# A change to a kernel

A Trainium2 kernel in Tile for eight cores. Each change is traced through the code before it is run; then its result is given, and at the end why.

## The inputs

From the reference program:

~~~python
D_MODEL = 1024
BATCH = 1
SEQ = 512
DEPTH = 1
N_META = 16
D_CONV_GRP = D_MODEL
CONV_WIDTH = 3
CONV_HEADS = 8
SSD_HEADS = 16
SSD_HEAD_DIM = 64
D_SSD = SSD_HEADS * SSD_HEAD_DIM
SSD_GROUPS = 4
D_STATE = 128
SSD_CONV = 4
CHUNK = 128
D_MIX = D_CONV_GRP + D_SSD
SSD_XBC = D_SSD + 2 * SSD_GROUPS * D_STATE
D_IN_PROJ = 3 * D_CONV_GRP + D_SSD + SSD_XBC + SSD_HEADS
N_EXPERTS = 32
TOP_K = 4
D_FF = D_MODEL
SWIGLU_ALPHA = 1.702
SWIGLU_LIMIT = 7.0
MOE_BLOCK = 128
EPS = 1e-5
kernel_name = "hymba_conv_ssd_moe_layer"
_drawn_inputs = setup_float32
def setup_float32(seed: int = 0) -> dict:
    key = jax.random.key(0)
    ks = jax.random.split(key, 24)
    f32 = jnp.float32
    nrm = lambda k, shp, s: jax.random.normal(k, shp, f32) * s
    dt = jnp.exp(jax.random.uniform(ks[9], (DEPTH, SSD_HEADS), f32)
                 * (jnp.log(0.1) - jnp.log(0.001)) + jnp.log(0.001))
    return {
        "x": nrm(ks[0], (BATCH, SEQ, D_MODEL), 1.0),
        "meta_tokens": nrm(ks[1], (N_META, D_MODEL), 1.0),
        "norm_mix_w": 1.0 + nrm(ks[2], (DEPTH, D_MODEL), 0.02),
        "w_in": nrm(ks[3], (DEPTH, D_MODEL, D_IN_PROJ), D_MODEL ** -0.5),
        "conv_short_w": nrm(ks[4], (DEPTH, CONV_WIDTH, D_CONV_GRP), CONV_WIDTH ** -0.5),
        "conv_norm_w": 1.0 + nrm(ks[5], (DEPTH, D_CONV_GRP), 0.02),
        "ssd_conv_w": nrm(ks[6], (DEPTH, SSD_CONV, SSD_XBC), SSD_CONV ** -0.5),
        "ssd_conv_b": nrm(ks[7], (DEPTH, SSD_XBC), 0.01),
        "ssd_dt_bias": dt + jnp.log(-jnp.expm1(-dt)),
        "ssd_a_log": jnp.log(jax.random.uniform(ks[8], (DEPTH, SSD_HEADS), f32, 1.0, 16.0)),
        "ssd_d": 1.0 + nrm(ks[10], (DEPTH, SSD_HEADS), 0.1),
        "ssd_norm_w": 1.0 + nrm(ks[11], (DEPTH, D_SSD), 0.02),
        "w_out": nrm(ks[12], (DEPTH, D_MIX, D_MODEL), D_MIX ** -0.5),
        "norm_ffn_w": 1.0 + nrm(ks[13], (DEPTH, D_MODEL), 0.02),
        "router_w": nrm(ks[14], (DEPTH, D_MODEL, N_EXPERTS), D_MODEL ** -0.5),
        "router_b": nrm(ks[15], (DEPTH, N_EXPERTS), 0.01),
        "w_gate_up": nrm(ks[16], (DEPTH, N_EXPERTS, D_MODEL, 2 * D_FF), D_MODEL ** -0.5),
        "b_gate_up": nrm(ks[17], (DEPTH, N_EXPERTS, 2 * D_FF), 0.01),
        "w_down": nrm(ks[18], (DEPTH, N_EXPERTS, D_FF, D_MODEL), D_FF ** -0.5),
        "b_down": nrm(ks[19], (DEPTH, N_EXPERTS, D_MODEL), 0.01),
        "norm_final_w": 1.0 + nrm(ks[20], (D_MODEL,), 0.02),
    }
def setup_float32(seed=0):
    import zlib
    import numpy as np
    out = dict(_drawn_inputs(seed))
    spreads = {}
    factors = {'b_gate_up': 8.0, 'b_down': 8.0, 'norm_final_w': 2.946}
    for name, (base, spread) in spreads.items():
        noise = np.random.default_rng([zlib.crc32(name.encode()), seed]).standard_normal(out[name].shape)
        drawn = base * np.exp(spread * noise) if base else spread * noise
        out[name] = __import__('jax').numpy.asarray(drawn.astype(out[name].dtype))
    for name, factor in factors.items():
        out[name] = (out[name] * factor).astype(out[name].dtype)
    return out
def setup_inputs():
    return {k: jnp.asarray(v).astype(jnp.bfloat16) for k, v in setup_float32(0).items()}
~~~

## The kernel

This version passes the check below. Parts that the changes do not touch are left out, as marked.

~~~python
from contextlib import ExitStack
from concourse import mybir
import concourse.bass as bass
ALL = ("core_a", "core_b", "hbm")
AF = mybir.ActivationFunctionType
OP = mybir.AluOpType
BF = mybir.dt.bfloat16
F32 = mybir.dt.float32
FH = mybir.dt.float16
AX = mybir.AxisListType
ET = mybir.EngineType
EPS = 1e-5
C = 128
NSLOT = 8
DEPTH = 3
LNEXP = "natural_log_exp_and_others"
SILU = "silu_and_others"
DBG = {}
def input_shard_spec():
    return {
        "w_gate_up": (None, ALL, None, None),
        "w_down": (None, ALL, None, None),
        "b_gate_up": (None, ALL, None),
        "b_down": (None, ALL, None),
        "conv_short_w": (None, None, ALL),
        "conv_norm_w": (None, ALL),
        "ssd_norm_w": (None, ALL),
        "ssd_dt_bias": (None, ALL),
        "ssd_a_log": (None, ALL),
        "ssd_d": (None, ALL),
    }
def kernel(tc, ins, outs):
    nc = tc.nc
    out = outs[0]
    V, A, T, G, SP = nc.vector, nc.scalar, nc.tensor, nc.gpsimd, nc.sync
    GROUPS = [list(range(8))]
    pid = nc.partition_id()
    grp = pid // 2
    def dbg(name, ap):
        if name in DBG:
            d = nc.dram_tensor("dbg_" + name, list(ap.shape), ap.dtype)
            SP.dma_start(out=d[tuple(slice(None) for _ in ap.shape)], in_=ap)
    def dep(a, b, why):
        tc.add_manual_dep(a.ins, b.ins.name,
                          mybir.DependencyInfo(mybir.DependencyClass.Sync, mybir.DependencyReason.DATA), reason=why)
    def after(a, b):
        tc.add_manual_dep(a.ins, b.ins.name,
                          mybir.DependencyInfo(mybir.DependencyClass.NoSync, mybir.DependencyReason.DATA), reason="order")
    def gather_all(dst, src, stream):
        with tc.collective(replica_groups=GROUPS, shared_outs=[dst], sems=1, stream=stream) as cc:
            inc = cc.remote_dma_broadcast_einops(dst, src, remote_sem=cc.sems[0], repeat="R p f -> S p R f")
            cc.wait_inc(cc.sems[0], inc, acquire=[dst])
# ... lines 53 to 56 left out
    ):
        order.enter_context(tc.manual_schedule(engines={ET.Activation, ET.PE, ET.DVE}))
        hpay = [kp.tile([128, 2, 194], BF, name=f"hpay{i}") for i in range(2)]
        vb = kp.tile([128, 104], F32, name="vb")
        h16s = [kp.tile([128, 2, 128], FH, name=f"h16{i}") for i in range(2)]
        rbt = kp.tile([128, 32], BF, name="rbt")
        epsc = kp.tile([128, 1], F32, name="epsc")
        onec = kp.tile([128, 1], F32, name="onec")
        ones = kp.tile([128, 128], BF, name="ones")
        ident = kp.tile([128, 128], BF, name="ident")
        Us = kp.tile([128, 128], BF, name="Us")
        iota1 = kp.tile([128, C], BF, name="iota1")
# ... lines 69 to 72 left out
        ):
            A.preload_act_table_set(LNEXP)
            X = wp.tile([128, 8192], BF, name="xslot", tag="w")
            W = wp.tile([128, 8192], BF, name="winslot", tag="w")
            xt = X[:, 0:4096].rearrange("p (t d) -> p t d", t=4)
            xn = X[:, 4096:8192].bitcast(FH).rearrange("p (t d) -> p t d", t=4)
            xm = mp.tile([16, 2, 1024], BF, name="xm", tag="acc")
            id16 = mp.tile([128, 128], FH, name="id16")
            rowsA = mp.tile([32, 128], BF, name="rowsA")
            rowsB = mp.tile([104, 128], BF, name="rowsB")
# ... lines 83 to 93 left out
            def wload_in(i, nme):
                win[nme] = W[:, 1024 * i:1024 * i + 1024].rearrange("p (k e) -> p k e", k=8)
                SP.dma_start(out=win[nme], in_=w3[:, :, bass.ds(offs[nme], 128)])
# ... lines 97 to 109 left out
            V.tensor_copy(id16[:], ident[:])
            V.memset(epsc[:], EPS)
            V.memset(onec[:], 1.0)
            dtb = mp.tile([128, 2], BF, name="dtb")
            G.dma_start(out=dtb[:], in_=ins["ssd_dt_bias"][0].partition_broadcast(128))
            alog = mp.tile([128, 2], BF, name="alog")
# ... lines 116 to 120 left out
            dcb = mp.tile([128, 1], BF, name="dcb")
            for h in range(2):
                G.dma_start(out=dcb[64 * h:64 * h + 64, :], in_=ins["ssd_d"][0, h:h + 1].partition_broadcast(64))
            U = mp.tile([128, 128], BF, name="U")
            G.affine_select(out=U[:], in_=ones[:], compare_op=OP.is_ge, fill=0.0, base=0,
                            pattern=[[1, 128]], channel_multiplier=-1)
            Ls = mp.tile([128, 128], BF, name="Ls")
            G.affine_select(out=Ls[:], in_=ones[:], compare_op=OP.is_gt, fill=0.0, base=0,
                            pattern=[[-1, 128]], channel_multiplier=1)
            zb = mp.tile([128, 256], BF, name="zb")
            G.memset(zb[:], 0.0)
            NEG = mp.tile([128, 2, 128], BF, name="NEG")
            G.affine_select(out=NEG[:], in_=zb[:].rearrange("p (h l) -> p h l", h=2), compare_op=OP.is_ge,
                            fill=-1e30, base=0, pattern=[[0, 2], [1, 128]], channel_multiplier=-1)
            wo = mp.tile([128, 16, 128], BF, name="wo")
            last_in = SP.dma_start(out=wo[:], in_=ins["w_out"][0].rearrange("(k p) e -> p k e", p=128)[:, :, bass.ds(pid * 128, 128)])
            xcol = mp.tile([128, 4, 128], BF, name="xcol")
            G.tensor_copy(xcol[:], xt[:, :, bass.ds(pid * 128, 128)])
            rwc = mp.tile([128, 32], BF, name="rwc")
            G.dma_start(out=rwc[:], in_=ins["router_w"][0, bass.ds(pid * 128, 128), :])
            wnb = mp.tile([128, 128], BF, name="wnb")
# ... lines 142 to 149 left out
            wfin = kp.tile([64, 1024], BF, name="wfin")
            G.dma_start(out=wfin[:], in_=ins["norm_final_w"][:].partition_broadcast(64))
            wt = {}
            prev = []
            hold = {}
            def wload(e, part):
                w = wp.tile([128, 8192], BF, name=f"w{e}_{part}", tag="w")
                w3_ = w[:].rearrange("p (k f) -> p k f", k=8)
                if part < 2:
                    src = ins["w_gate_up"][0, e].rearrange("(k p) f -> p k f", p=128)[:, :, 1024 * part:1024 * part + 1024]
                else:
                    src = ins["w_down"][0, e].rearrange("(k p) f -> p k f", p=128)
                for c in range(4):
# ... lines 163 to 170 left out
            def wnext(n):
                for _ in range(n):
                    wload(*pieces.pop(0))
            wnext(3)
            va = mp.tile([128, 32], F32, name="va")
            diag = mp.tile([128, 15, 128], BF, name="diag")
            nT = mp.tile([128, 8, 528], FH, name="nT", tag="nT")
            uT = {q: mp.tile([128, 531], FH, name="u_" + q) for q in ("B", "C", "xs")}
            sT = {q: mp.tile([128, 528], FH, name="s_" + q) for q in ("B", "C", "xs")}
            for q in uT:
                V.memset(uT[q][:, 0:3], 0.0)
            cxs = mp.tile([128, 528], FH, name="cxs", tag="cxs")
            uc = mp.tile([128, 530], FH, name="uc")
            V.memset(uc[:, 0:2], 0.0)
            cbs = mp.tile([128, 512], FH, name="cbs")
            zs = mp.tile([128, 512], FH, name="zs")
            pva = pm.tile([128, 32], BF, name="pva", tag="tr")
            T.transpose(pva[:, 0:8], rowsA[0:8, :], ident[0:8, 0:8])
            V.tensor_copy(va[:, 0:8], pva[:, 0:8])
            warm = pm.tile([128, 512], F32, name="warm", tag="py", bufs=1)
            for i in range(22):
                T.matmul(warm[:, 0:128], ones[:], ones[:], start=True, stop=True)
            ss = mp.tile([128, 5], F32, name="ss")
            rs = mp.tile([128, 5], F32, name="rs")
            tiles = [(1, xt[:, 0], xn[:, 0], 128, 16), (0, xm[:, 0], xm[:, 1].bitcast(FH), 16, 0)] + \
                    [(t + 1, xt[:, t], xn[:, t], 128, 16 + 128 * t) for t in range(1, 4)]
            def xsq(j):
                i, x_, xn_, P, off = tiles[j]
                A.activation(out=xn_, in_=x_, func=AF.Square, accum_out=ss[:P, i:i + 1])
            def xrs(j):
                i, x_, xn_, P, off = tiles[j]
                A.activation(out=rs[:P, i:i + 1], in_=ss[:P, i:i + 1], func=AF.Ln, scale=1.0 / 1024, bias=epsc[:P])
                A.activation(out=rs[:P, i:i + 1], in_=rs[:P, i:i + 1], func=AF.Exp, scale=-0.5)
            def xsc(j):
                i, x_, xn_, P, off = tiles[j]
                V.tensor_scalar(out=xn_, in0=x_, scalar1=rs[:P, i:i + 1], scalar2=None, op0=OP.mult)
            def xtr(j):
                i, x_, xn_, P, off = tiles[j]
                pt = pm.tile([128, 8, 128], FH, name="pt", tag="tr")
                for k in range(8):
                    T.transpose(pt[:, k, 0:P], xn_[:, 128 * k:128 * k + 128], id16[:P, :P])
                V.tensor_tensor(out=nT[:, :, off:off + P], in0=pt[:, :, 0:P],
                                in1=va[:, 0:8].unsqueeze(2).to_broadcast([128, 8, P]), op=OP.mult)
            halves = [(0, 272), (272, 528)]
            def proj(nme, lo, hi):
                ps = pm.tile([128, 512], F32, name="ps_" + nme, tag="pj")
                for k in range(8):
                    T.matmul(ps[:, 0:hi - lo], win[nme][:, k], nT[:, k, lo:hi], start=(k == 0), stop=(k == 7))
                return ps
            def uproj(nme, i, eng):
                lo, hi = halves[i]
                ps = proj(nme, lo, hi)
                if eng is A:
                    A.copy(uT[nme][:, 3 + lo:3 + hi], ps[:, 0:hi - lo])
                else:
                    V.tensor_copy(uT[nme][:, 3 + lo:3 + hi], ps[:, 0:hi - lo])
            QI = {"xs": 0, "B": 1, "C": 2}
            def conv(nme, i):
                lo, hi = halves[i]
                q = QI[nme]
                ps = pm.tile([128, 512], F32, name="pc_" + nme, tag="pj")
                for k in range(4):
                    T.matmul(ps[:, 0:hi - lo], diag[:, 4 * q + k], uT[nme][:, lo + k:hi + k], start=(k == 0), stop=(k == 3))
                A.activation(out=sT[nme][:, lo:hi], in_=ps[:, 0:hi - lo], func=AF.Silu, bias=va[:, 20 + q:21 + q])
            def zproj(i):
                lo, hi = halves[i]
                ps = proj("z", lo, hi)
                l2 = max(lo, 16)
                A.activation(out=zs[:, l2 - 16:hi - 16], in_=ps[:, l2 - lo:hi - lo], func=AF.Silu)
            pdt = pm.tile([128, 5, 2], F32, name="pdt", tag="pd", bufs=1)
            def dtproj(js):
                for j in js:
                    i, x_, xn_, P, off = tiles[j]
                    for k in range(8):
                        T.matmul(pdt[:P, i, :], nT[:, k, off:off + P], wdt[:, k, :], start=(k == 0), stop=(k == 7))
# ... lines 246 to 270 left out
            dtr = mp.tile([128, 5, 2], F32, name="dtr")
            V.memset(dtr[:], 0.0)
            V.tensor_tensor(out=dtr[:, 1:5], in0=pdt[:, 1:5], in1=dtb[:].unsqueeze(1).to_broadcast([128, 4, 2]), op=OP.add)
            V.tensor_tensor(out=dtr[:16, 0], in0=pdt[:16, 0], in1=dtb[:16], op=OP.add)
            dta = mp.tile([128, 5, 2], F32, name="dta")
            V.scalar_tensor_tensor(out=dta[:], in0=dtr[:], scalar=-1.0, in1=dtr[:], op0=OP.mult, op1=OP.min)
            aexp = mp.tile([128, 2], F32, name="aexp")
            A.activation(out=aexp[:], in_=alog[:], func=AF.Exp)
            A.activation(out=dta[:], in_=dta[:], func=AF.Exp)
            A.activation(out=dta[:], in_=dta[:], func=AF.Ln, bias=onec[:])
            dt1 = mp.tile([128, 5, 2], F32, name="dt1")
            V.scalar_tensor_tensor(out=dt1[:], in0=dtr[:], scalar=0.0, in1=dta[:], op0=OP.max, op1=OP.add)
            dt = mp.tile([128, 5, 2], F32, name="dt")
            V.memset(dt[:], 0.0)
            V.tensor_copy(dt[:, 1:5], dt1[:, 1:5])
            V.tensor_copy(dt[:16, 0], dt1[:16, 0])
            da = mp.tile([128, 5, 2], F32, name="da")
            V.scalar_tensor_tensor(out=da[:], in0=dt[:], scalar=-1.0, in1=aexp[:].unsqueeze(1).to_broadcast([128, 5, 2]),
                                   op0=OP.mult, op1=OP.mult)
            dah = mp.tile([128, 5, 2], BF, name="dah")
            V.tensor_copy(dah[:], da[:])
            dal = mp.tile([128, 5, 2], BF, name="dal")
            V.tensor_tensor(out=dal[:], in0=da[:], in1=dah[:], op=OP.subtract)
            pva2 = pm.tile([128, 32], BF, name="pva2", tag="tr")
            T.transpose(pva2[:], rowsA[:], ident[0:32, 0:32])
            V.tensor_copy(va[:, 8:32], pva2[:, 8:32])
            for q in range(3):
                for k in range(4):
                    i = 4 * q + k
                    V.tensor_scalar(out=diag[:, i], in0=ident[:], scalar1=va[:, 8 + i:9 + i], scalar2=None, op0=OP.mult)
            uproj("xs", 1, V)
            A.preload_act_table_set(SILU)
            conv("xs", 0)
            uproj("B", 1, V)
# ... lines 305 to 307 left out
            pcol = pm.tile([128, 2, 10], F32, name="pcol", tag="pd", bufs=1)
# ... lines 309 to 316 left out
            dabh = mp.tile([128, 8, 128], BF, name="dabh", tag="d1")
            V.tensor_copy(dabh[:], dah[:, 1:5].rearrange("p c h -> p (c h)").unsqueeze(2).to_broadcast([128, 8, 128]))
            dabl = mp.tile([128, 8, 128], BF, name="dabl", tag="d2")
            V.tensor_copy(dabl[:], dal[:, 1:5].rearrange("p c h -> p (c h)").unsqueeze(2).to_broadcast([128, 8, 128]))
            nacs = mp.tile([128, 10], F32, name="nacs")
            V.tensor_scalar(out=nacs[:], in0=pcol[:, 0], scalar1=-1.0, scalar2=None, op0=OP.mult)
            zproj(0)
            zproj(1)
            A.preload_act_table_set(LNEXP)
            dte = mp.tile([128, 5, 2], F32, name="dte")
            A.activation(out=dte[:].rearrange("p c h -> p (c h)"), in_=pcol[:, 1], func=AF.Exp)
            last_dte = V.tensor_tensor(out=dte[:], in0=dte[:], in1=dt[:], op=OP.mult)
            eab = kp.tile([128, 4, 2, 2, 128], FH, name="eab", tag="hall0")
            order.close()
            def decays(c):
                pab = pm.tile([128, 2, 2, 128], F32, name="pab", tag="sm")
# ... lines 333 to 336 left out
                for h in range(2):
# ... lines 338 to 340 left out
                    T.matmul(pab[:, 1, h], ident[:], NEG[:, h], start=False, stop=True)
                A.activation(out=eab[:, c - 1, 0], in_=pab[:, 0], func=AF.Exp)
                for h in range(2):
                    A.activation(out=eab[:, c - 1, 1, h], in_=pab[:, 1, h], func=AF.Exp, bias=nacs[:, 2 * c + h:2 * c + h + 1])
            for i in range(12, 15):
                V.tensor_scalar(out=diag[:, i], in0=ident[:], scalar1=va[:, 11 + i:12 + i], scalar2=None, op0=OP.mult)
            dcf = mp.tile([128, 1], F32, name="dcf")
            after(V.tensor_copy(dcf[:], dcb[:]), last_dte)
            py = pm.tile([128, 512], F32, name="py", tag="py", bufs=1)
            st = mp.tile([128, 128], F32, name="st")
            yspw = [mp.tile([128, 130], F32, name=f"ysp{i}") for i in range(2)]
            ysp = [w_[:].bitcast(FH) for w_ in yspw]
            ysw = mp.tile([128, 2, 8, 130], F32, name="ysall")
            ysall = ysw[:].bitcast(FH)
            ycp = mp.tile([128, 512], FH, name="ycp")
            yc0all = kp.tile([128, 8, 256], FH, name="yc0all", tag="hall1")
            stb_box = [None]
            def chunk(c):
                lo, P = (0, 16) if c == 0 else (16 + 128 * (c - 1), 128)
                stb = stb_box[0]
                ptx = pm.tile([128, 2, 128], FH, name="ptx", tag="tr")
                T.transpose(ptx[:P, 0], sT["xs"][:, lo:lo + P], id16[:])
                px3 = ptx[:P, 0].rearrange("s (h p) -> s h p", h=2)
                if c < 4:
                    xdd = sp_.tile([128, 2, 64], FH, name="xdd")
                    bsb = sp_.tile([128, 128], FH, name="bsb")
# ... lines 367 to 369 left out
                    pst = pm.tile([128, 128], F32, name="pst", tag="sm")
                    T.matmul(pst[:], bsb[:P], xdd[:P].rearrange("s h p -> s (h p)"), start=True, stop=True)
                if c > 0:
                    xdt = sp_.tile([128, 2, 64], FH, name="xdt")
                    V.tensor_tensor(out=xdt[:P], in0=px3, in1=dt[:P, c].unsqueeze(2).to_broadcast([P, 2, 64]), op=OP.mult)
                    pcb = pm.tile([128, 128], F32, name="pcb", tag="sm")
                    T.matmul(pcb[:], sT["B"][:, lo:lo + 128], sT["C"][:, lo:lo + 128], start=True, stop=True)
                    M = sp_.tile([128, 2, 128], FH, name="M")
                    V.tensor_tensor(out=M[:], in0=eab[:, c - 1, 1], in1=pcb[:].unsqueeze(1).to_broadcast([128, 2, 128]), op=OP.mult)
                    Cs = sp_.tile([128, 2, 128], FH, name="Cs")
# ... lines 380 to 385 left out
                if c < 4:
                    stb = sp_.tile([128, 128], FH, name="stb")
                    if c == 0:
                        V.tensor_copy(st[:], pst[:])
                    else:
                        for h in range(2):
                            s_ = slice(64 * h, 64 * h + 64)
                            V.scalar_tensor_tensor(out=st[:, s_], in0=st[:, s_], scalar=eab[:, c - 1, 0, h, 127:128], in1=pst[:, s_],
                                                   op0=OP.mult, op1=OP.add)
                    V.tensor_copy(stb[:], st[:])
                    stb_box[0] = stb
            def gated(i):
                lo = 256 * i
                y2 = mp.tile([128, 256], F32, name=f"y2_{i}", tag="d1")
                V.scalar_tensor_tensor(out=y2[:], in0=sT["xs"][:, 16 + lo:272 + lo], scalar=dcf[:], in1=py[:, lo:lo + 256], op0=OP.mult, op1=OP.add)
                yz = sp_.tile([128, 256], FH, name="yz")
                V.tensor_tensor(out=yz[:], in0=y2[:], in1=zs[:, lo:lo + 256], op=OP.mult)
                V.tensor_scalar(out=ysp[i][:, 0:256], in0=yz[:], scalar1=va[:, 27:28], scalar2=None, op0=OP.mult)
                sq = sp_.tile([128, 256], BF, name="sq")
                A.activation(out=sq[:], in_=yz[:], func=AF.Square)
                psq = pm.tile([128, 2], F32, name="psq", tag="sm")
                for t in range(2):
# ... lines 408 to 411 left out
            def cproj(i):
                lo, hi = halves[i]
                ps = proj("cx", lo, hi)
                A.copy(cxs[:, lo:hi], ps[:, 0:hi - lo])
                ps = proj("cc", lo, hi)
                V.tensor_tensor(out=uc[:, 2 + lo:2 + hi], in0=ps[:, 0:hi - lo], in1=cxs[:, lo:hi], op=OP.mult)
                ps = proj("cb", lo, hi)
                l2 = max(lo, 16)
                A.copy(cbs[:, l2 - 16:hi - 16], ps[:, l2 - lo:hi - lo])
            yc = mp.tile([128, 512], FH, name="yc")
            sqc = mp.tile([128, 512], BF, name="sqc")
            ln = mp.tile([128, 512], F32, name="ln", tag="d2")
            ycall = [yc0all, None]
            def convhalf(i):
                cs = slice(256 * i, 256 * i + 256)
                pcv = pm.tile([128, 256], F32, name="pcv", tag="pj")
                for k in range(3):
                    T.matmul(pcv[:], diag[:, 12 + k], uc[:, 16 + 256 * i + k:272 + 256 * i + k], start=(k == 0), stop=(k == 2))
                V.tensor_tensor(out=yc[:, cs], in0=pcv[:], in1=cbs[:, cs], op=OP.mult)
                A.activation(out=sqc[:, cs], in_=yc[:, cs], func=AF.Square)
                psc = pm.tile([128, 256], F32, name="psc", tag="pj")
                T.matmul(psc[:], ones[:], sqc[:, cs], start=True, stop=True)
                A.activation(out=ln[:, cs], in_=psc[:], func=AF.Ln, scale=1.0 / 128, bias=epsc[:])
                A.activation(out=ln[:, cs], in_=ln[:, cs], func=AF.Exp, scale=-0.5)
                V.scalar_tensor_tensor(out=ycp[:, cs], in0=yc[:, cs], scalar=va[:, 26:27], in1=ln[:, cs], op0=OP.mult, op1=OP.mult)
                if i:
                    ycall[1] = mp.tile([128, 8, 256], FH, name="yc1all", tag="nT")
# ... lines 439 to 455 left out
            s16 = kp.tile([128, 16], F32, name="s16")
            V.tensor_reduce(out=s16[:], in_=ident[:].rearrange("p (q m) -> p m q", q=8), axis=AX.X, op=OP.add)
            selT = kp.tile([128, 4, 64], BF, name="selT")
            V.memset(selT[:], 0.0)
            for t in range(4):
                V.tensor_copy(selT[:, t, 16 * t:16 * t + 16], s16[:])
            pvb = pm.tile([128, 104], BF, name="pvb", tag="tr")
            T.transpose(pvb[:], rowsB[:], ident[0:104, 0:104])
            V.tensor_copy(vb[:], pvb[:])
            vlin = vb[:, 8:72].rearrange("p (e w f) -> p e w f", e=4, w=2)[:, :, 1]
            V.tensor_scalar(out=vlin, in0=vlin, scalar1=1.0, scalar2=None, op0=OP.add)
            V.tensor_scalar(out=vb[:, 72:104], in0=vb[:, 72:104], scalar1=1.702, scalar2=None, op0=OP.mult)
            rwf = mp.tile([128, 32], F32, name="rwf")
            V.tensor_scalar(out=rwf[:], in0=rwc[:], scalar1=va[:, 28:29], scalar2=None, op0=OP.mult)
            rwh = mp.tile([128, 32], BF, name="rwh")
            V.tensor_copy(rwh[:], rwf[:])
            rwl = mp.tile([128, 32], BF, name="rwl")
            V.tensor_tensor(out=rwl[:], in0=rwf[:], in1=rwh[:], op=OP.subtract)
            acc = mp.tile([128, 4, 128], F32, name="acc", tag="acc")
            hall = [kp.tile([128, 8, 388], BF, name=f"hall{i}", tag=f"hall{i}") for i in range(2)]
            def convcols(i):
                pcw = pm.tile([128, 2, 128], F32, name="pcw", tag="pd", bufs=1)
                for t2 in range(2):
                    t = 2 * i + t2
                    for k in range(8):
                        T.matmul(pcw[:, t2], ycall[i][:, k, 128 * t2:128 * t2 + 128], wo[:, k], start=(k == 0), stop=(k == 7))
                V.tensor_tensor(out=acc[:, 2 * i:2 * i + 2], in0=pcw[:], in1=xcol[:, 2 * i:2 * i + 2], op=OP.add)
            first_pw = []
            for i in range(2):
                convcols(i)
                hp = hpay[i]
                hsq = sp_.tile([128, 2], F32, name="hsq")
                sqj = sp_.tile([128, 128], BF, name="sqj")
                pht = pm.tile([128, 2, 128], FH, name="pht", tag="tr")
                h16 = h16s[i]
                hT = sp_.tile([128, 2, 128], FH, name="hT")
                plg = pm.tile([128, 2, 32], F32, name="plg", tag="sm")
                sg = sp_.tile([128, 4, 2], F32, name="sg")
                sgv = ysw[:, i, :, 128:130].rearrange("p (g r) t -> p g r t", r=2)
                V.tensor_tensor(out=sg[:], in0=sgv[:, :, 0], in1=sgv[:, :, 1], op=OP.add)
                rg = sp_.tile([128, 4, 2], F32, name="rg")
                A.activation(out=rg[:], in_=sg[:], func=AF.Ln, scale=1.0 / 256, bias=epsc[:])
                A.activation(out=rg[:], in_=rg[:], func=AF.Exp, scale=-0.5)
                for t2 in range(2):
                    t = 2 * i + t2
                    pw = pm.tile([128, 4, 128], F32, name="pw", tag="pj")
# ... lines 502 to 507 left out
                    for g in range(4):
                        V.scalar_tensor_tensor(out=h16[:, t2] if g == 3 else acc[:, t], in0=pw[:, g], scalar=rg[:, g, t2:t2 + 1],
                                               in1=acc[:, t], op0=OP.mult, op1=OP.add)
                    T.transpose(pht[:, t2], h16[:, t2], id16[:])
                    A.copy(hT[:, t2], pht[:, t2])
                    T.matmul(plg[:, t2], hT[:, t2], rwh[:], start=True, stop=False)
                    T.matmul(plg[:, t2], hT[:, t2], rwl[:], start=False, stop=True)
                    A.activation(out=sqj[:], in_=h16[:, t2], func=AF.Square, accum_out=hsq[:, t2:t2 + 1])
                G.tensor_tensor(out=hp[:, :, 0:128], in0=h16[:], in1=wnb[:].unsqueeze(1).to_broadcast([128, 2, 128]), op=OP.mult)
                V.tensor_copy(hp[:, :, 160], hsq[:])
# ... lines 518 to 522 left out
        with (
            tc.sbuf_pool(name="moe", bufs=1) as ep,
            tc.sbuf_pool(name="ew", bufs=2) as ew,
            tc.psum_pool(name="ph", bufs=1) as ph,
            tc.psum_pool(name="pyy", bufs=3) as pyy,
        ):
            hv = [hall[i][:].rearrange("p r (t f) -> p r t f", t=2) for i in range(2)]
            gl = ep.tile([128, 4, 4], F32, name="gl")
            mk = ep.tile([128, 4, 4], BF, name="mk")
            rsf = ep.tile([128, 4], F32, name="rsf")
            S = ep.tile([128, 4, 4, C], BF, name="S", tag="fall0")
            gm = ep.tile([128, 4, 32], F32, name="gm")
            lg = ep.tile([128, 4, 32], F32, name="lg")
            m8 = ep.tile([128, 4, 8], F32, name="m8")
            nm = ep.tile([128, 4], F32, name="nm")
            gs = ep.tile([128, 4], F32, name="gs")
            hbank = [ph.tile([128, 4, C], F32, name=f"hbank{i}") for i in range(5)]
            for hb in hbank:
                V.memset(hb[:], 0.0)
            if True:
                first_pl = []
                warm2 = pyy.tile([128, 512], F32, name="warm2", tag="y")
                for i in range(2):
                    pl = pyy.tile([128, 2, 33], F32, name="pl", tag="y")
# ... lines 547 to 550 left out
                    for _ in range(5 - 2 * i):
                        w_ = T.matmul(warm2[:], ident[:], hall[0][:].rearrange("p r f -> p (r f)")[:, 0:512], start=True, stop=True)
                        after(w_, last_pl)
                    A.activation(out=rsf[:, t0:t0 + 2], in_=pl[:, :, 32], func=AF.Ln, scale=1.0 / 1024, bias=epsc[:])
                    A.activation(out=rsf[:, t0:t0 + 2], in_=rsf[:, t0:t0 + 2], func=AF.Exp, scale=-0.5)
                    for t2 in range(2):
                        t = t0 + t2
                        V.scalar_tensor_tensor(out=lg[:, t], in0=pl[:, t2, 0:32], scalar=rsf[:, t:t + 1], in1=rbt[:], op0=OP.mult, op1=OP.add)
                        V.max(out=m8[:, t], in_=lg[:, t])
                    V.tensor_tensor(out=mk[:, t0:t0 + 2], in0=lg[:, t0:t0 + 2, bass.ds(pid * 4, 4)],
                                    in1=m8[:, t0:t0 + 2, 3:4].to_broadcast([128, 2, 4]), op=OP.is_ge)
                    V.tensor_scalar(out=nm[:, t0:t0 + 2], in0=m8[:, t0:t0 + 2, 0], scalar1=-1.0, scalar2=None, op0=OP.mult)
                    for t2 in range(2):
                        t = t0 + t2
                        last_exp = A.activation(out=gm[:, t], in_=lg[:, t], func=AF.Exp, bias=nm[:, t:t + 1])
                dbg("lg", lg[:])
                ppos = pyy.tile([128, 5, 4], F32, name="ppos", tag="y")
                for t in range(4):
                    for t2 in range(t + 1):
                        T.matmul(ppos[:, t], (Us if t2 == t else ones)[:], mk[:, t2], start=(t2 == 0), stop=(t2 == t))
                for t in range(4):
                    T.matmul(ppos[:, 4], ones[:], mk[:, t], start=(t == 0), stop=(t == 3))
                cnt = ep.tile([128, 4], mybir.dt.int32, name="cnt")
                V.tensor_scalar(out=cnt[:], in0=ppos[:, 4], scalar1=1.0, scalar2=float(C), op0=OP.max, op1=OP.min)
                posm = ep.tile([128, 4, 4], F32, name="posm")
                V.scalar_tensor_tensor(out=posm[:], in0=ppos[:, 0:4], scalar=1.0, in1=mk[:], op0=OP.add, op1=OP.mult)
            hold[15] = hold[16] = hold[17] = last_y
            hold[18] = hold[19] = hold[20] = last_h
            wnext(5)
            shp = []
            def count(es):
                rs_ = [T.shape_register(e) for e in es]
                ns = [T.value_load(cnt[0:1, e:e + 1], min_val=1, max_val=C) for e in es]
                mv = T.move_shape(rs_, [[(1, n)] for n in ns])
                shp.extend((r_, mv) for r_ in rs_)
            def dyn(ap, e):
                return ap.shape_from_register(shp[e][0])
            def mm(out_, w_, x_, e, start, stop):
                after(T.matmul(dyn(out_, e), w_, dyn(x_, e), start=start, stop=stop), shp[e][1])
            ST = ep.tile([C, 4, 4, 128], BF, name="ST", tag="fall1")
            g17 = ep.tile([128, 4, 4], F32, name="g17")
            ysb = [ep.tile([C, 1024], BF, name=f"ysb{e}") for e in range(4)]
            part = ep.tile([128, 4, 4, 256], BF, name="part")
            bank = iter(range(100))
            xg, act, sgt, pty, yT, Ge = {}, {}, {}, {}, {}, {}
            def nextbank():
                return hbank[next(bank) % 5]
            def cols(o):
                return vb[:, o:o + 4].unsqueeze(2).to_broadcast([128, 4, C])
            def onehot(e, eng):
                for t in range(4):
                    eng.tensor_scalar(out=S[:, t, e], in0=iota1[:], scalar1=posm[:, t, e:e + 1], scalar2=rsf[:, t:t + 1],
                                      op0=OP.is_equal, op1=OP.mult)
            def gated(e, eng):
                Ge[e] = ew.tile([128, 4, C], BF, name="Ge")
                for t in range(4):
                    eng.tensor_scalar(out=Ge[e][:, t], in0=iota1[:], scalar1=posm[:, t, e:e + 1], scalar2=g17[:, t, e:e + 1],
                                      op0=OP.is_equal, op1=OP.mult)
            px = {}
            def gather(e):
                for dq in range(2):
                    px[e, dq] = nextbank()
                    for dd in range(4):
                        for t in range(4):
                            mm(px[e, dq][:, dd], hv[t // 2][:, 4 * dq + dd, t % 2, 0:128], S[:, t, e], e, t == 0, t == 3)
            def gather_out(e):
                xg[e] = ew.tile([128, 8, C], BF, name="xg")
                A.copy(xg[e][:, 0:4], px[e, 0][:])
                (A.copy if e else V.tensor_copy)(xg[e][:, 4:8], px[e, 1][:])
            def gated_T(e):
                pst2 = pyy.tile([C, 4, 128], BF, name="pst2", tag="y")
                for t in range(4):
                    T.transpose(pst2[:, t], Ge[e][:, t], ident[:])
                A.copy(ST[:, e], pst2[:])
            def up(e, b):
                which, fq = b // 2, b % 2
                if b == 0:
                    sgt[e] = ew.tile([128, 8, C], BF, name="sg_")
                    act[e] = ew.tile([128, 8, C], BF, name="act")
                w = wt[e, which]
                hps = nextbank()
                for ff in range(4):
                    f = 4 * fq + ff
                    for k in range(8):
                        mm(hps[:, ff], w[:, k, 128 * f:128 * f + 128], xg[e][:, k], e, k == 0, k == 7)
                xb = ew.tile([128, 4, C], BF, name="xb", bufs=4)
                n = 2 if b == 3 else 4
                for f0 in range(0, 4, n):
                    fs = slice(4 * fq + f0, 4 * fq + f0 + n)
                    x_ = xb[:, f0:f0 + n]
                    o = 8 + 16 * e + 4 * b + f0
                    V.tensor_tensor(out=x_, in0=hps[:, f0:f0 + n], in1=vb[:, o:o + n].unsqueeze(2).to_broadcast([128, n, C]), op=OP.add)
                    if which == 0:
                        V.tensor_scalar(out=x_, in0=x_, scalar1=7.0, scalar2=None, op0=OP.min)
                        last = A.activation(out=sgt[e][:, fs], in_=x_, func=AF.Silu, scale=1.702)
                    else:
                        V.tensor_scalar(out=x_, in0=x_, scalar1=8.0, scalar2=-6.0, op0=OP.min, op1=OP.max)
                        last = V.tensor_tensor(out=act[e][:, fs], in0=x_, in1=sgt[e][:, fs], op=OP.mult)
                return last
            def down(e, dq):
                if dq == 0:
                    yT[e] = ew.tile([128, 8, C], BF, name="yT", bufs=1)
                yps = nextbank()
                for dd in range(4):
                    d = 4 * dq + dd
                    for k in range(8):
                        mm(yps[:, dd], wt[e, 2][:, k, 128 * d:128 * d + 128], act[e][:, k], e, k == 0, k == 7)
                V.tensor_tensor(out=yT[e][:, 4 * dq:4 * dq + 4], in0=yps[:], in1=cols(72 + 8 * e + 4 * dq), op=OP.add)
            def turn(e, dq):
                if dq == 0:
                    pty[e] = pyy.tile([C, 8, 128], BF, name="pty", tag="y")
                for dd in range(4):
                    T.transpose(pty[e][:, 4 * dq + dd], yT[e][:, 4 * dq + dd], ident[:])
                (V.tensor_copy if e == 3 and dq == 0 else A.copy)(ysb[e][:, 512 * dq:512 * dq + 512],
                                                  pty[e][:, 4 * dq:4 * dq + 4].rearrange("p a d -> p (a d)"))
            def combine(n, eng):
                t, hf = n // 2, n % 2
                ps = pyy.tile([128, 512], F32, name="pcomb", tag="y")
                for e in range(3):
                    T.matmul(ps[:], ST[:, e, t], ysb[e][:, 512 * hf:512 * hf + 512], start=(e == 0), stop=(e == 2))
                (eng.copy if eng is A else eng.tensor_copy)(part[:, 2 * hf:2 * hf + 2, t], ps[:].rearrange("p (c d) -> p c d", c=2))
                if n % 4 == 3:
                    o = part[:, bass.ds(grp, 1), t - 1:t + 1, bass.ds((pid % 2) * 128, 128)].rearrange("p c t d -> p (c t) d")
                    V.tensor_tensor(out=o, in0=o, in1=h16s[t // 2][:], op=OP.add)
            def lastdown(c):
                if c == 0:
                    yT[3] = ew.tile([128, 8, C], BF, name="yT", bufs=1)
                yps = nextbank()
                for dd in range(2):
                    d = 2 * c + dd
                    for k in range(8):
                        mm(yps[:, dd], wt[3, 2][:, k, 128 * d:128 * d + 128], act[3][:, k], 3, k == 0, k == 7)
                o = 72 + 24 + 2 * c
                V.tensor_tensor(out=yT[3][:, 2 * c:2 * c + 2], in0=yps[:, 0:2], in1=vb[:, o:o + 2].unsqueeze(2).to_broadcast([128, 2, C]), op=OP.add)
            def lastturn(c, eng):
                ps = pyy.tile([C, 2, 128], BF, name="ptq", tag="y")
                for dd in range(2):
                    T.transpose(ps[:, dd], yT[3][:, 2 * c + dd], ident[:])
                (eng.copy if eng is A else eng.tensor_copy)(ysb[3][:, 256 * c:256 * c + 256], ps[:].rearrange("p a d -> p (a d)"))
            def finish(c):
                cs = slice(256 * c, 256 * c + 256)
                for i in range(2):
                    ps = nextbank()[:].rearrange("p a c -> p (a c)").rearrange("p (t d) -> p t d", t=2)
                    o = part[:, c, 2 * i:2 * i + 2]
                    if i == 0:
                        T.matmul(ps, ident[:], o, start=True, stop=False)
                    for t2 in range(2):
                        T.matmul(ps[:, t2], ST[:, 3, 2 * i + t2], ysb[3][:, cs], start=(i == 1), stop=(i == 1 or t2 == 1))
                    if i == 0:
                        last = A.copy(o, ps)
                    else:
                        V.tensor_tensor(out=o, in0=ps, in1=o, op=OP.add)
                return last
            after(A.preload_act_table_set(SILU), last_exp)
            with tc.manual_schedule(engines={ET.Activation, ET.PE, ET.DVE}):
                for _ in range(4):
                    T.matmul(warm2[:], ident[:], hall[0][:].rearrange("p r f -> p (r f)")[:, 0:512], start=True, stop=True)
                count([0])
                for _ in range(4):
                    T.matmul(warm2[:, 0:256], ident[:], hall[0][:].rearrange("p r f -> p (r f)")[:, 0:256], start=True, stop=True)
                onehot(0, V)
                for t in range(4):
                    V.scalar_tensor_tensor(out=gm[:, t], in0=lg[:, t], scalar=m8[:, t, 3:4], in1=gm[:, t], op0=OP.is_ge, op1=OP.mult,
                                           accum_out=gs[:, t:t + 1])
                V.reciprocal(out=gs[:], in_=gs[:])
                V.tensor_tensor(out=gl[:], in0=gm[:, :, bass.ds(pid * 4, 4)],
                                in1=gs[:].unsqueeze(2).to_broadcast([128, 4, 4]), op=OP.mult)
                V.tensor_scalar(out=g17[:], in0=gl[:], scalar1=1.0 / 1.702, scalar2=None, op0=OP.mult)
                gather(0)
                count([1])
                gather_out(0)
                for e in range(3):
                    up(e, 0)
                    up(e, 1)
                    if e == 0:
                        onehot(1, G)
                    up(e, 2)
                    up(e, 3)
                    gather(e + 1)
                    gather_out(e + 1)
                    if e:
                        turn(e - 1, 1)
                        gated_T(e - 1)
                    if e < 2:
                        count([e + 2])
                    wnext(min(2, len(pieces)))
                    down(e, 0)
                    if e < 2:
                        onehot(e + 2, G)
                    if e == 2:
                        gated(2, G)
                    down(e, 1)
                    gated([0, 1, 3][e], G)
                    turn(e, 0)
                    wnext(min(1, len(pieces)))
                wnext(len(pieces))
                up(3, 0)
                turn(2, 1)
                gated_T(2)
                last_silu = up(3, 1)
                gated_T(3)
                for n in range(3):
                    combine(n, [A, A, V][n])
                up(3, 2)
                combine(3, A)
                combine(4, A)
                up(3, 3)
                for n in range(5, 8):
                    combine(n, A)
                lastdown(0)
                lastdown(1)
                lastturn(0, A)
                lastdown(2)
                lastturn(1, A)
                finish(0)
                lastdown(3)
                lastturn(2, A)
                finish(1)
                lastturn(3, A)
                finish(2)
                last_fin = finish(3)
            after(A.preload_act_table_set(LNEXP), last_fin)
            s3 = ep.tile([64, 8], F32, name="s3")
            r3 = ep.tile([64, 1], F32, name="r3")
            fo = ep.tile([64, 4, 256], BF, name="fo")
            fw = ep.tile([64, 3, 256], F32, name="fw")
            moew = wp.tile([128, 8192], BF, name="moew", tag="w")
            moe = [moew[:, 1024 * i:1024 * i + 1024].rearrange("p (t d) -> p t d", t=4) for i in range(4)]
            fall = [ep.tile([128, 4, 512], BF, name=f"fall{i}", tag=f"fall{i}") for i in range(2)]
            wf = wfin[:].rearrange("p (c d) -> p c d", c=4)
            for i in range(4):
                with tc.collective(replica_groups=GROUPS, shared_outs=[moe[i]], sems=1, stream=f"rs{i}") as cc:
                    inc = cc.remote_dma_broadcast_einops(moe[i], part[:, i], remote_sem=cc.sems[0],
                                                         rearrange="R (S p) u d -> S (R p) u d")
                    cc.wait_inc(cc.sems[0], inc, acquire=[moe[i]])
                po = pyy.tile([64, 256], F32, name="po", tag="y")
                for t in range(4):
                    T.matmul(po[:], selT[:, t], moe[i][:, t], start=(t == 0), stop=(t == 3))
                A.activation(out=fo[:, i], in_=po[:], func=AF.Square, accum_out=s3[:, i:i + 1])
                if i < 3:
                    V.tensor_tensor(out=fw[:, i], in0=po[:], in1=wf[:, i], op=OP.mult)
                if i == 2:
                    V.tensor_reduce(out=s3[:, 4:5], in_=s3[:, 0:3], axis=AX.X, op=OP.add)
                    V.tensor_scalar(out=s3[:, 5:6], in0=s3[:, 4:5], scalar1=1.0 / 1024, scalar2=EPS, op0=OP.mult, op1=OP.add)
            A.activation(out=r3[:], in_=s3[:, 3:4], func=AF.Ln, scale=1.0 / 1024, bias=s3[:, 5:6])
            A.activation(out=r3[:], in_=r3[:], func=AF.Exp, scale=-0.5)
            V.tensor_scalar(out=fo[:, 0], in0=fw[:, 0], scalar1=r3[:], scalar2=None, op0=OP.mult)
            A.activation(out=fo[:, 1], in_=fw[:, 1], func=AF.Copy, scale=r3[:])
            V.tensor_scalar(out=fo[:, 2], in0=fw[:, 2], scalar1=r3[:], scalar2=None, op0=OP.mult)
            V.scalar_tensor_tensor(out=fo[:, 3], in0=po[:], scalar=r3[:], in1=wf[:, 3], op0=OP.mult, op1=OP.mult)
            for i in range(4):
                fl = fall[i // 2][:].rearrange("p t d -> p (t d)")[:, 1024 * (i % 2):1024 * (i % 2) + 1024].rearrange("p (t d) -> p t d", t=4)
                with tc.collective(replica_groups=GROUPS, shared_outs=[fl], sems=1, stream=f"ag{i}") as cc:
                    inc = cc.remote_dma_broadcast_einops(fl, fo[:, i], remote_sem=cc.sems[0],
                                                         repeat="R (u p) d -> S (R p) u d", sizes=dict(u=4))
                    cc.wait_inc(cc.sems[0], inc, acquire=[fl])
                SP.dma_start(out=out[0, :, 256 * i:256 * i + 256].rearrange("(t p) d -> p t d", p=128), in_=fl)
~~~

## The check

Each version is built for the chip and then run in the instruction-level simulator with its race detector on. The run must end, and the outputs must be finite and agree with the reference within bounds. A version can fail by a data race, a semaphore race, a deadlock, NaN or inf, wrong values, a read of memory that it has not written, or a refusal by the build. The simulator fills memory that was never written with NaN and refuses most reads of bytes that still belong to an earlier tile. Tile gives a tile its slot at its first write; tiles of one tag take their slots in the order in which the code first writes them, while other ready work may be reordered; a deadlock over slots is found when the kernel is built. The race detector takes semaphore waits and drains, with what follows from them, as order. Queue order serves between TensorE's matmuls and transposes, except in the row-tile case below; on another engine it does not order a compute instruction's write after an earlier compute instruction's read, whatever the distance. It also counts as data races, when nothing orders them, two engines on one PSUM bank and 32-partition quadrant, reads included; two matmuls from different row tiles of one tiling mode into one bank and quadrant; and two Pool instructions in which different Q7 cores both read or both write the same 16 partitions, the cores being counted from each operand's start partition. A wait on an engine's compute instruction covers its earlier compute instructions. Most reads of SBUF or PSUM bytes last written under another tensor's name are refused, padding included.

## Change 1, to the kernel above

~~~diff
--- before.py
+++ after.py
@@ -663,11 +663,17 @@
                     T.transpose(pty[e][:, 4 * dq + dd], yT[e][:, 4 * dq + dd], ident[:])
                 (V.tensor_copy if e == 3 and dq == 0 else A.copy)(ysb[e][:, 512 * dq:512 * dq + 512],
                                                   pty[e][:, 4 * dq:4 * dq + 4].rearrange("p a d -> p (a d)"))
-            def combine(n, eng):
+            pcs = {}
+            def combine_a(n, es):
                 t, hf = n // 2, n % 2
-                ps = pyy.tile([128, 512], F32, name="pcomb", tag="y")
-                for e in range(3):
-                    T.matmul(ps[:], ST[:, e, t], ysb[e][:, 512 * hf:512 * hf + 512], start=(e == 0), stop=(e == 2))
+                if n not in pcs:
+                    pcs[n] = pyy.tile([128, 512], F32, name="pcomb", tag="y")
+                for e in es:
+                    T.matmul(pcs[n][:], ST[:, e, t], ysb[e][:, 512 * hf:512 * hf + 512], start=(e == 0), stop=(e == 2))
+            def combine(n, eng, es=(0, 1, 2)):
+                t, hf = n // 2, n % 2
+                combine_a(n, es)
+                ps = pcs[n]
                 (eng.copy if eng is A else eng.tensor_copy)(part[:, 2 * hf:2 * hf + 2, t], ps[:].rearrange("p (c d) -> p c d", c=2))
                 if n % 4 == 3:
                     o = part[:, bass.ds(grp, 1), t - 1:t + 1, bass.ds((pid % 2) * 128, 128)].rearrange("p c t d -> p (c t) d")
@@ -689,7 +695,7 @@
                 (eng.copy if eng is A else eng.tensor_copy)(ysb[3][:, 256 * c:256 * c + 256], ps[:].rearrange("p a d -> p (a d)"))
             def finish(c):
                 cs = slice(256 * c, 256 * c + 256)
-                for i in range(2):
+                for i in (1, 0):
                     ps = nextbank()[:].rearrange("p a c -> p (a c)").rearrange("p (t d) -> p t d", t=2)
                     o = part[:, c, 2 * i:2 * i + 2]
                     if i == 0:
@@ -733,6 +739,8 @@
                         gated_T(e - 1)
                     if e < 2:
                         count([e + 2])
+                    else:
+                        combine_a(0, (0, 1))
                     wnext(min(2, len(pieces)))
                     down(e, 0)
                     if e < 2:
@@ -749,7 +757,8 @@
                 gated_T(2)
                 last_silu = up(3, 1)
                 gated_T(3)
-                for n in range(3):
+                combine(0, A, (2,))
+                for n in range(1, 3):
                     combine(n, [A, A, V][n])
                 up(3, 2)
                 combine(3, A)
@@ -769,7 +778,6 @@
                 lastturn(3, A)
                 finish(2)
                 last_fin = finish(3)
-            after(A.preload_act_table_set(LNEXP), last_fin)
             s3 = ep.tile([64, 8], F32, name="s3")
             r3 = ep.tile([64, 1], F32, name="r3")
             fo = ep.tile([64, 4, 256], BF, name="fo")
@@ -778,6 +786,7 @@
             moe = [moew[:, 1024 * i:1024 * i + 1024].rearrange("p (t d) -> p t d", t=4) for i in range(4)]
             fall = [ep.tile([128, 4, 512], BF, name=f"fall{i}", tag=f"fall{i}") for i in range(2)]
             wf = wfin[:].rearrange("p (c d) -> p c d", c=4)
+            G.tensor_scalar(out=wfin[:], in0=wfin[:], scalar1=32.0, scalar2=None, op0=OP.mult)
             for i in range(4):
                 with tc.collective(replica_groups=GROUPS, shared_outs=[moe[i]], sems=1, stream=f"rs{i}") as cc:
                     inc = cc.remote_dma_broadcast_einops(moe[i], part[:, i], remote_sem=cc.sems[0],
@@ -791,9 +800,8 @@
                     V.tensor_tensor(out=fw[:, i], in0=po[:], in1=wf[:, i], op=OP.mult)
                 if i == 2:
                     V.tensor_reduce(out=s3[:, 4:5], in_=s3[:, 0:3], axis=AX.X, op=OP.add)
-                    V.tensor_scalar(out=s3[:, 5:6], in0=s3[:, 4:5], scalar1=1.0 / 1024, scalar2=EPS, op0=OP.mult, op1=OP.add)
-            A.activation(out=r3[:], in_=s3[:, 3:4], func=AF.Ln, scale=1.0 / 1024, bias=s3[:, 5:6])
-            A.activation(out=r3[:], in_=r3[:], func=AF.Exp, scale=-0.5)
+                    V.tensor_scalar(out=s3[:, 5:6], in0=s3[:, 4:5], scalar1=1024 * EPS, scalar2=None, op0=OP.add)
+            G.tensor_scalar(out=r3[:], in0=s3[:, 3:4], scalar1=s3[:, 5:6], scalar2=-0.5, op0=OP.add, op1=OP.pow)
             V.tensor_scalar(out=fo[:, 0], in0=fw[:, 0], scalar1=r3[:], scalar2=None, op0=OP.mult)
             A.activation(out=fo[:, 1], in_=fw[:, 1], func=AF.Copy, scale=r3[:])
             V.tensor_scalar(out=fo[:, 2], in0=fw[:, 2], scalar1=r3[:], scalar2=None, op0=OP.mult)
~~~

### Trace

1. Hunks, in order.
 (a) `combine` is split: `combine_a(n, es)` creates `pcs[n]` (pool `pyy`, tag "y", 3 one-bank slots) and issues the matmuls; `combine` adds the evacuation.
 (b) `finish` runs i in (1, 0), which swaps the two `hbank` picks.
 (c) At e == 2, `combine_a(0, (0, 1))` is issued before `down(2, 0)`.
 (d) After `gated_T(3)`, `combine(0, A, (2,))` finishes n = 0; n = 1, 2 follow whole.
 (e) The `LNEXP` preload after `finish(3)` goes.
 (f) Pool scales `wfin` by 32 in place.
 (g) `s3[:, 5:6]` becomes sum + 1024·EPS; `r3` comes from one Pool add-and-pow in place of Ln and Exp.

2. Data for (c). The early matmuls read `ST[:, 0, 0]`, `ST[:, 1, 0]`, and `ysb[0]`, `ysb[1]` in columns 0:512. `gated_T(0)` is issued at e = 1, and `gated_T(1)` at e = 2 under `if e:`, just above the new call. `ysb[0]` columns 0:512 come from `turn(0, 0)` at the end of e = 0, and `ysb[1]` from `turn(1, 0)` at the end of e = 1. Every writer precedes the reader in program order, so Tile places the ACT-to-PE waits. The ACT copies involved wait only for earlier PE transposes.

3. Flags for n = 0. The matmuls are e = 0 with start=True, stop=False; e = 1 with both False; later e = 2 with stop=True. Does anything clear the bits between? The Trainium skill's PSUM page says a `first_mm` clears the bank it targets on the quadrants written. Between the two calls come `down(2, ·)` and `up(3, ·)`, into `hbank` tiles, and transposes into `pty[2]` and two `pst2` tiles. Each is a separate bank while `pcs[0]` is live: 5 for `ph` plus 3 for `pyy` is 8. So e = 2 adds onto e = 0 + e = 1, the same sum as before.

4. Slots of tag "y" around n = 0. First-write order is now `pty[1]`, `pst2`(1), `pcomb`0, `pty[2]`, `pst2`(2), `pst2`(3), `pcomb`1. At `pst2`(2) the live tiles are `pcomb`0 and `pty[2]`, so the third slot serves. At `pst2`(3), `pcomb`0 is still open, with its last matmul and copy later in PE and ACT order. Would `pst2`(3) be forced into that very slot, three allocations back? That would be a deadlock, since `gated_T(3)` precedes `combine(0, A, (2,))` on the manually ordered PE queue.

5. Test of that suspicion. Slots come from a pool of free ones, not by strict rotation. The printed code needs this already: `warm2`, `pl`, `pl`, `ppos` are four "y" tiles in three slots. `warm2` is written again after `count([0])`, which loads `cnt`, which is computed from `ppos`. Rotation would put `ppos` in `warm2`'s slot and close a cycle in the base, which passes. So `pst2`(3) may take the slot of `pty[2]`, whose final read is the A.copy of `turn(2, 1)`, issued before `up(3, 1)`, or that of `pst2`(2). Both copies depend only on earlier PE work. No cycle follows.

6. The later trips: `pcomb`1 needs a slot while `pcomb`0, `pst2`(3) and one other may be live, and the releasing copies are all earlier on ACT. For n = 1 to 7, `n not in pcs` holds, `es` defaults to (0, 1, 2), and the start and stop flags are as before. With n = 0 the key exists, so no second tile is made. The n = 3 and n = 7 additions into `part` keep their place after the copies for their token pair.

7. `finish` with i = 1 first. `ps` is a bank of 2 × 256 fp32, exactly 2 KiB. For i = 1, t2 = 0 and t2 = 1 each start: the second clears bits but not the finished first half, and nothing accumulates afterwards. V then adds `part[:, c, 2:4]`. For i = 0 the identity matmul seeds both halves from `part[:, c, 0:2]`, then each half adds once, and A copies back. The pairs of `part` are disjoint, and `last` is set in the last trip, so the return is bound. Bank picks still advance by two per `finish`, each hazard following the tile handle. On V, the addition in `finish(1)` still follows the `lastdown(3)` addition, as PE order does.

8. The removed preload. Its only dependency was `last_fin`, with no data behind it. The remaining ACT functions afterwards are Square and Copy; Ln and Exp are both gone from the tail. The ScalarE page states that a compiler pass puts a load before every activation that needs one, so no function meets a wrong set.

9. The in-place `wfin` scaling. The bytes are written by the `G.dma_start` broadcast into the 64-partition tile under the same name. Tile orders DMA, then Pool, then the V reads through `wf`, a view of that tile; creating the view earlier reads nothing. Input and output start on the same partition, so each Q7 core touches its own 16 partitions. Multiplying bf16 by 32 only raises the exponent: values near 3 become near 94, exactly.

10. The arithmetic. Old: (sum/1024 + EPS)^-0.5 = 32·(sum + 1024·EPS)^-0.5. New `r3` is the second factor without the 32, which now sits in `wf`. Do all four quarters get it once? `fw[:, 0:3]` multiply `po` by `wf[:, i]`; `fo[:, 3]` uses `wf[:, 3]`. Yes. `s3[:, 5:6]` is the sum of three squares plus 0.01024, and `s3[:, 3:4]` completes it. The base is positive, so the power is finite.

11. Operands of the Pool power. `s3` and `r3` are SBUF fp32, so the no-PSUM rule for GpSimd holds. `scalar1` is a [64, 1] pointer and `scalar2` an immediate, a form near that of `onehot` on G, which has two pointers. Whether Pool takes `OP.pow` the Trainium skill does not say; the operand shapes give no objection, but some risk stays with the builder.

12. Ordering of the power. `s3[:, 3:4]` is the ACT accumulator output of i = 3, `s3[:, 5:6]` is V's; both are written first, and Tile adds waits. Readers of `r3` on V and ACT wait for Pool. V overwriting `fo[:, 0]` follows ACT's Square through this chain. Earlier Pool instructions use other tiles starting at the same partition.

13. Weighing. The riskiest new access is the long-lived `pcs[0]` across `pst2`(3), closed by `pty[2]`'s release at the copy of `turn(2, 1)`. The remaining doubt is `pow` on Pool, a build refusal if anything. No wrong value or unordered access was found; the forecast is a pass.

Verdict before the run: it passes the check (chance of passing: 86 in 100).

### Result

The version was refused by the build.

~~~text
AssertionError: tensor_scalar on nc.gpsimd: op0=add and op1=pow must each be one of bypass, add, subtract, mult, max, min, is_equal, is_gt, is_ge, is_le, is_lt, the Pool engine's TENSOR_SCALAR op set (neuron-cc: NCC_IXCG966 "Instruction engine check failed (Pool)"; a bit-vector op pair is a Vector-engine-only form there, NCC_IBIR766). not_equal and the bit-vector ops run on nc.vector.tensor_scalar; divide, pow, mod and abs_max on neither engine's tensor_scalar
~~~

## Trying a fix

The message refuses the one `tensor_scalar` on `nc.gpsimd` with `op0=add` and `op1=pow`: `add` is in Pool's set, `pow` is not, and `pow` is on neither engine's `tensor_scalar`. That is the new `r3` line; step 11 left this open. The other printed Pool `tensor_scalar` calls, the new `wfin` scaling included, use only `is_equal` and `mult`. Moving the line to V would be refused too. A repair has to supply (`s3[:, 3:4]` + `s3[:, 5:6]`)^-0.5 by permitted operations. ScalarE gives it as exp(-0.5 · ln(sum)), with `s3[:, 5:6]` as bias and no 1/1024, since `wfin` carries the 32 and the bias is already sum + 1024·EPS. Step 8 dropped the `LNEXP` preload only because Ln and Exp had left the tail, so that line returns with them.

~~~diff
--- before.py
+++ after.py
@@ -779,4 +779,5 @@
                 finish(2)
                 last_fin = finish(3)
+            after(A.preload_act_table_set(LNEXP), last_fin)
             s3 = ep.tile([64, 8], F32, name="s3")
             r3 = ep.tile([64, 1], F32, name="r3")
@@ -802,5 +803,6 @@
                     V.tensor_reduce(out=s3[:, 4:5], in_=s3[:, 0:3], axis=AX.X, op=OP.add)
                     V.tensor_scalar(out=s3[:, 5:6], in0=s3[:, 4:5], scalar1=1024 * EPS, scalar2=None, op0=OP.add)
-            G.tensor_scalar(out=r3[:], in0=s3[:, 3:4], scalar1=s3[:, 5:6], scalar2=-0.5, op0=OP.add, op1=OP.pow)
+            A.activation(out=r3[:], in_=s3[:, 3:4], func=AF.Ln, bias=s3[:, 5:6])
+            A.activation(out=r3[:], in_=r3[:], func=AF.Exp, scale=-0.5)
             V.tensor_scalar(out=fo[:, 0], in0=fw[:, 0], scalar1=r3[:], scalar2=None, op0=OP.mult)
             A.activation(out=fo[:, 1], in_=fw[:, 1], func=AF.Copy, scale=r3[:])
~~~

No `pow` remains, and Ln and Exp on the same [64, 1] tiles stood in the passing base. The logarithm's argument is 1024 times larger, still an ordinary positive fp32, and the factor 32 in `wfin` cancels it. `last_fin` is bound by the i = 0 copy, so the preload keeps its anchor. No slot or bank is added. What remains is a fault the refusal hid, chiefly in the long-lived `pcs[0]` or the swapped `finish`; both trace as ordered. Chance of passing: 90 in 100.

The patched version passed the check.

The patch cures the refusal: the version builds and passes with the `wfin` scaling, 1024·EPS, the split `combine` and the swapped `finish` kept. It gives up the power on Pool and the removal of the `LNEXP` preload, so ScalarE again does Ln and Exp. None of the hunks is proven alone, nor is whether Ln and Exp need the explicit preload; the patched version was not run on a chip.

## Why change 1 failed

The deciding rule comes from the message: both ops of a Pool `tensor_scalar` must be in that engine's set, whatever the shapes and dtypes of the operands. Before the change the inverse root was Ln then Exp on ScalarE, and the printed Pool `tensor_scalar` calls, in `onehot` and `gated`, stayed inside the set with `is_equal` and `mult`.

On a chip. The build refuses this version, so no program exists and nothing reaches a chip.

On a chip. The build refuses this version, so no program exists and nothing reaches a chip.

The trace in hindsight. Step 11 went wrong. It found the right line and asked whether Pool takes `OP.pow`, then let "the operand shapes give no objection" stand in for an answer; step 13 carried that open point into a pass. Shapes say nothing about the op set. The printed code gave a warning, not the rule: `pow` appears nowhere in the printed part of the kernel before the change, on any engine, and every inverse root printed there is Ln then Exp on ScalarE. The likeness to `onehot` covered the pointer operand only.

Step 5 reached a right conclusion from evidence that does not carry it. It counted the tiles in the order of their creation, but a slot is given at the first write. The printed writes of `warm2` come `after(w_, last_pl)`, so unless a left-out line writes `warm2` earlier, the order is the first `pl`, `warm2`, the second `pl`, `ppos`. Strict rotation would then put `ppos` in the slot of the first `pl`, with no cycle through `warm2`. The patched version is the better evidence: strict rotation would put the `pst2` of `gated_T(3)` in the slot of the open `pcs[0]`, a deadlock by step 4, and that version was built and passed.

The split of `combine` from steps 3 to 6, the (1, 0) order of step 7 and the scaling of steps 9 and 10 all stand in the patched version, which passed: its outputs agree with the reference within bounds with the 32 in `wfin` and 1024·EPS in `s3[:, 5:6]`. Step 8's removal of the preload is not in it, so no run shows that.

To carry over. When a change moves arithmetic to a Pool `tensor_scalar`, check each of `op0` and `op1` against that engine's `tensor_scalar` op list before the operands; `pow` is on neither the Pool nor the Vector engine's `tensor_scalar` list, and an op that no passing line uses is an open question, not a pass.
